# A change to a kernel

A Trainium2 kernel in raw Bass. Each change is traced through the code before it is run; then its result is given, and at the end why.

## The inputs

From the reference program:

~~~python
D_MODEL = 1024
BATCH = 1
SEQ = 256
DEPTH = 2
CHUNK = 64
Q_BLOCK = 128
CONV_WIDTH = 1024
CONV_GROUPS = 16
CONV_K = 3
MLA_HEADS = 16
QK_NOPE = 64
QK_ROPE = 32
V_DIM = 64
Q_LORA = 256
KV_LORA = 128
ROPE_THETA = 10000.0
N_BRANCH = 2
D_FF_DENSE = 2816
N_EXPERTS = 8
TOP_K = 2
D_FF_EXPERT = 1792
N_DENSE = (DEPTH + 1) // 2
N_MOE = DEPTH // 2
EPS = 1e-6
IN_SIZES = (CONV_WIDTH, CONV_WIDTH, CONV_WIDTH, Q_LORA, KV_LORA + QK_ROPE, N_BRANCH * D_MODEL)
IN_COLS = sum(IN_SIZES)
kernel_name = "hybrid_shortconv_mla_moe_trunk"
_drawn_inputs = setup_inputs
def setup_inputs(seed: int = 0) -> dict:
    key = jax.random.key(seed)
    ks = jax.random.split(key, 32)
    def nrm(k, shape, fan_in):
        return jax.random.normal(k, shape, jnp.float32) * (fan_in ** -0.5)
    def gain(k, shape):
        return 1.0 + 0.05 * jax.random.normal(k, shape, jnp.float32)
    x = jax.random.normal(ks[0], (BATCH, SEQ, D_MODEL), jnp.float32)
    offset = jax.random.randint(ks[1], (BATCH,), 0, 64, dtype=jnp.int32) * CHUNK
    positions = offset[:, None] + jnp.arange(SEQ, dtype=jnp.int32)[None, :]
    H = MLA_HEADS
    return {
        "x": x,
        "positions": positions,
        "norm_mix": gain(ks[2], (DEPTH, D_MODEL)),
        "w_in": nrm(ks[3], (DEPTH, D_MODEL, IN_COLS), D_MODEL),
        "b_gate": 0.02 * jax.random.normal(ks[4], (DEPTH, N_BRANCH * D_MODEL), jnp.float32),
        "conv_w": nrm(ks[5], (DEPTH, CONV_K, 1, CONV_WIDTH), CONV_K),
        "w_conv_out": nrm(ks[6], (DEPTH, CONV_WIDTH, D_MODEL), CONV_WIDTH),
        "norm_q": gain(ks[7], (DEPTH, Q_LORA)),
        "norm_kv": gain(ks[8], (DEPTH, KV_LORA)),
        "w_uq": nrm(ks[9], (DEPTH, Q_LORA, H * (QK_NOPE + QK_ROPE)), Q_LORA),
        "w_ukv": nrm(ks[10], (DEPTH, KV_LORA, H * (QK_NOPE + V_DIM)), KV_LORA),
        "w_attn_out": nrm(ks[11], (DEPTH, H * V_DIM, D_MODEL), H * V_DIM),
        "w_mix_out": nrm(ks[12], (DEPTH, D_MODEL, D_MODEL), D_MODEL),
        "norm_ffn": gain(ks[13], (DEPTH, D_MODEL)),
        "dense_w_gate": nrm(ks[14], (N_DENSE, D_MODEL, D_FF_DENSE), D_MODEL),
        "dense_w_up": nrm(ks[15], (N_DENSE, D_MODEL, D_FF_DENSE), D_MODEL),
        "dense_w_down": nrm(ks[16], (N_DENSE, D_FF_DENSE, D_MODEL), D_FF_DENSE),
        "router_w": nrm(ks[17], (N_MOE, D_MODEL, N_EXPERTS), D_MODEL),
        "moe_w_gate": nrm(ks[18], (N_MOE, N_EXPERTS, D_MODEL, D_FF_EXPERT), D_MODEL),
        "moe_w_up": nrm(ks[19], (N_MOE, N_EXPERTS, D_MODEL, D_FF_EXPERT), D_MODEL),
        "moe_w_down": nrm(ks[20], (N_MOE, N_EXPERTS, D_FF_EXPERT, D_MODEL), D_FF_EXPERT),
        "norm_final": gain(ks[21], (D_MODEL,)),
    }
def setup_inputs(seed=0):
    import zlib
    import numpy as np
    out = dict(_drawn_inputs(seed))
    spreads = {}
    factors = {'norm_q': 2.828, 'norm_kv': 3.466}
    for name, (base, spread) in spreads.items():
        noise = np.random.default_rng([zlib.crc32(name.encode()), seed]).standard_normal(out[name].shape)
        drawn = base * np.exp(spread * noise) if base else spread * noise
        out[name] = __import__('jax').numpy.asarray(drawn.astype(out[name].dtype))
    for name, factor in factors.items():
        out[name] = (out[name] * factor).astype(out[name].dtype)
    return out
~~~

## The kernel

This version passes the check below. Parts that the changes do not touch are left out, as marked.

~~~python
from contextlib import ExitStack
import concourse.bass as bass
import numpy as np
from concourse import mybir
F32 = mybir.dt.float32
F32R = mybir.dt.float32r
I32 = mybir.dt.int32
U32 = mybir.dt.uint32
ACT = mybir.ActivationFunctionType
ALU = mybir.AluOpType
AX = mybir.AxisListType.X
ds = bass.ds
P = 128
D = 1024
KC = D // P
S = 256
NT = S // P
DEPTH = 2
CHUNK = 64
CONV_K = 3
HEADS, NOPE, ROPE, VD = 16, 64, 32, 64
# ... lines 22 to 31 left out
NB = 512
# ... lines 33 to 35 left out
G_CHUNKS = ((0, 3), (3, 3), (6, 2))
COL_B, COL_C, COL_U, COL_LAT, COL_G = 0, D, 2 * D, 3 * D, 3 * D + LAT
BLK_LAT, BLK_CU, BLK_B, BLK_GATE0, BLK_UQ, BLK_UKV, BLK_CONV, BLK_GATE, BLK_CONV1, BLK_ATT, BLK_MIX, MIXER = (
# ... lines 39 to 42 left out
SLAB_SIZES = tuple(n * NB for _, n in G_CHUNKS)
# ... lines 44 to 67 left out
HALF = F_EXPERT // 2
HN, HK = HALF // 2, HALF // P
# ... lines 70 to 98 left out
def build_trunk(nc, x, positions, norm_mix, w_in, b_gate, conv_w, w_conv_out, norm_q, norm_kv, w_uq, w_ukv,
# ... lines 100 to 102 left out
    with ctx:
# ... lines 104 to 117 left out
        def sem(name):
            return ctx.enter_context(nc.semaphore(name))
# ... lines 120 to 123 left out
        aT_hi = place("aT_hi", [P, KC, S], F32R)
        aT_lo = place("aT_lo", [P, KC, S], F32R)
        ident = place("ident", [P, P])
# ... lines 127 to 129 left out
        COL_LAT_GAIN, COL_NORM = DEPTH * CONV_K * KC, DEPTH * (CONV_K * KC + LC)
        NCOL = COL_NORM + 2 * DEPTH * KC
        cols = place("cols", [P, NCOL])
# ... lines 133 to 142 left out
        gain0 = small[:, 52:52 + KC]
# ... lines 144 to 155 left out
        (proj, zT, q, k, v, sg_buf, hid_buf, hT_hi_buf, hT_lo_buf, rt, gain, sel, selT, slot_no, token_slot, chosen, tri, ones, tri_r, ones_r, counts, flag, iota_i, ang, turns, rowc, row0, pos_i, posf, freq) = regions(
# ... lines 157 to 166 left out
            [("ang", [P, 4, NT, RH]), ("turns", [P, 4, NT, RH]), ("rowc", [NCOL, P]), ("row0", [KC, P]),
             ("pos_i", [P, NT], I32), ("posf", [P, NT]), ("freq", [P, RH])])
        sg, hid = (b[:, 0:NT * HB].rearrange("p (t n) -> p t n", n=HB) for b in (sg_buf, hid_buf))
        hT_hi, hT_lo = (b[:, 0:HC * S].rearrange("p (c s) -> p c s", s=S) for b in (hT_hi_buf, hT_lo_buf))
# ... lines 171 to 173 left out
        acc = proj[:, 1, :, :].rearrange("p t (c s) -> p (t c) s", s=S)
        hT = mixed[:, :, :].rearrange("p t (c s) -> p (t c) s", s=S)
        bT_hi, bT_lo = place("bT_hi", [P, KC, S], F32R), place("bT_lo", [P, KC, S], F32R)
        p_buf, pT = place("p_buf", [P, 3 * P]), place("pT", [P, 3 * P])
        qkT, s_buf = mixed[:, 0, NB:2 * NB], mixed[:, 1, NB:NB + 3 * P]
        x_hiT, x_loT = (aT_hi, bT_hi), (aT_lo, bT_lo)
        rope_t = mixed[:, 0, :].rearrange("p (n h d) -> p n h d", n=4, h=HEADS)
        assert at[0] <= nc.sbuf_usable_end, at[0] - nc.sbuf_usable_end
# ... lines 182 to 199 stand in the diff
        lat_squared, lat_rstd_made, lat_scaled, lat_tr, lat_hi, lat_lo = (sem(n) for n in (
            "lat_squared", "lat_rstd_made", "lat_scaled", "lat_tr", "lat_hi", "lat_lo"))
        z_made, z_tr, z_in, b_tr, prod_made, prod_hi, prod_lo = (sem(n) for n in (
            "z_made", "z_tr", "z_in", "b_tr", "prod_made", "prod_hi", "prod_lo"))
        heads_ready, kv_act, qk_tr, qk_in, s_made, max_made, p_made, p_tr, p_in, o_made, o_in = (sem(n) for n in (
            "heads_ready", "kv_act", "qk_tr", "qk_in", "s_made", "max_made", "p_made", "p_tr", "p_in", "o_made", "o_in"))
        inv_made, gate_made, m_made = (sem(n) for n in ("inv_made", "gate_made", "m_made"))
        gu_made, silu_made, hid_made, hid_tr, hT_hi_made, hT_lo_made, h_new = (sem(n) for n in (
            "gu_made", "silu_made", "hid_made", "hid_tr", "hT_hi_made", "hT_lo_made", "h_new"))
        xn_hi_made, xn_lo_made, chosen_made, ranks_made, iota_made, flag_made, sel_made, x_hi_tr, x_lo_tr, x_hi_in, x_lo_in, selT_tr, selT_in, y_hi_made, y_lo_made, back_made = (
            sem(n) for n in ("xn_hi_made", "xn_lo_made", "chosen_made", "ranks_made", "iota_made", "flag_made", "sel_made", "x_hi_tr", "x_lo_tr",
                             "x_hi_in", "x_lo_in", "selT_tr", "selT_in", "y_hi_made", "y_lo_made", "back_made"))
        e_raw_in = [sem(f"e_raw_in{s}") for s in range(RAW_SLOTS)]
        e_hi_made, e_lo_made, e_used, e_silu_made, e_hid_made, e_hid_tr, e_hT_hi_made, e_hT_lo_made = (sem(n) for n in (
            "e_hi_made", "e_lo_made", "e_used", "e_silu_made", "e_hid_made", "e_hid_tr", "e_hT_hi_made", "e_hT_lo_made"))
        logits_made, lmax_made, lexp_made, rw_scaled, hT_act, hT_dve, ones_made, angle_made, sines_made = (sem(n) for n in (
            "logits_made", "lmax_made", "lexp_made", "rw_scaled", "hT_act", "hT_dve", "ones_made", "angle_made", "sines_made"))
        down_made, dve_link, pool_link, stored = (sem(n) for n in ("down_made", "dve_link", "pool_link", "stored"))
# ... lines 218 to 221 left out
        OUTS = 1 + PAIRS
        def by_dve(pair, t):
            return pair == PAIR_GATE0 or pair >= PAIR_GATE or (t == 0 and PAIR_UKV <= pair < PAIR_CONV)
        def wait_read(eng, L, pair, t):
            mine = [by_dve(p, t) == by_dve(pair, t) for p in range(PAIRS)]
# ... lines 227 to 234 stand in the diff
            else:
                eng.wait_ge(h_new, (4, 4 + 4 * EXPERTS)[N // 2 - 1])
        def tap_col(L, n, c):
            at_col = (L * CONV_K + n) * KC + c
            return cols[:, at_col:at_col + 1]
        def latent_gain_col(L, c):
            at_col = COL_LAT_GAIN + (2 * L + c if c < 2 else 2 * DEPTH + L)
            return cols[:, at_col:at_col + 1]
        FIRST = [(c, j, c - c0) for j, (c0, n) in enumerate(G_CHUNKS) for c in range(c0, c0 + n)]
        LAST_OF = {c0 + n - 1: j for j, (c0, n) in enumerate(G_CHUNKS)}
        def norm_gain_col(N, c):
            if N == 0:
                return gain0[:, c:c + 1]
            at_col = COL_NORM + (N % 2 * DEPTH + N // 2) * KC + c
            return cols[:, at_col:at_col + 1]
        def wait_out(eng, L, pair, t):
            if pair == PAIR_UKV and t == 1:
                pair, t = pair + 1, 0
            if t == 0:
                eng.wait_ge(out_made, OUTS * L + 1 + pair + 1)
            else:
                b, j = ((BLK_CU + pair, 2) if pair < PAIR_UQ else (BLK_UQ, pair - PAIR_UQ) if pair < PAIR_UKV else
                        (BLK_UKV, pair - PAIR_UKV - 1) if pair < PAIR_CONV else (BLK_CONV + pair - PAIR_CONV, 2))
                eng.wait_ge(used[j], MIX[L] + b + 1)
        def wait_pair_free(eng, L, pair, t):
            if pair >= 2:
                wait_read(eng, L, pair - 2, t)
# ... lines 262 to 268 left out
        def wait_x_read(eng, r, what):
            kind, n, q = what
            if kind == "hidden":
                eng.wait_ge(e_hT_lo_made, 2 * (STEPS * r + n) + q + 1)
            elif kind == "tokens_hi":
                eng.wait_ge(x_hi_in, 4 * (EXPERTS // 2 * r + n) + q + 1)
            elif kind == "tokens_lo":
                eng.wait_ge(x_lo_in, 4 * (EXPERTS // 2 * r + n) + q + 1)
            elif kind == "sel":
                eng.wait_ge(selT_in, EXPERTS // 2 * r + n + 1)
            else:
                eng.wait_ge(h_new, 4 + 4 * (EXPERTS * r + n) + q + 1)
        def second_round(eng, round_of, after=None):
            eng.wait_ge(flag_made, 1)
# ... lines 283 to 289 left out
        def _(sp):
            loaded_reg = sp.alloc_register("loaded")
            def load(b, j, first, parts, settled=False):
# ... lines 293 to 298 left out
                if settled or b >= 2:
                    sp.wait_ge(lo_made[j], b - 1)
                if settled or b >= 1:
                    sp.wait_ge(raw_in[j], loaded)
                for dst, src in parts:
                    sp.dma_start(dst, src).then_inc(raw_in[j], 16)
            def slot(b, j, n, width):
                return raw[:, b % 2, j, 0:n * width].rearrange("p (c n) -> p c n", n=width)
            def slab(b, first, w, col, width=NB):
                for j, (c0, n) in enumerate(G_CHUNKS):
                    load(b, j, first, [(slot(b, j, n, width), w[:, c0:c0 + n, col:col + width])])
# ... lines 310 to 317 left out
                load(b, 2, first, [(slot(b, 2, HC, D), w_down[:, ds(i * HC, HC), :])], True)
            def ffn(F, first, n, w_gate, w_up, w_down):
                gate_up(F, 0, first, w_gate, w_up, True)
                with sp.Fori(1, n) as i:
                    gate_up(F + i, i, first, w_gate, w_up, True)
# ... lines 323 to 335 stand in the diff
                    slab(B + BLK_LAT, B, w_in_c, COL_LAT, LAT)
                for s, col in enumerate((COL_C, COL_C + NB, COL_U, COL_U + NB, COL_B, COL_B + NB)):
                    slab(B + BLK_CU + s, B, w_in_c, col)
                slab(B + BLK_GATE0, B, w_in_c, COL_G)
                for j in range(3):
                    b = B + BLK_UQ
                    load(b, j, B, [(slot(b, j, 2, NB), chunks(w_uq[L])[:, :, j * NB:(j + 1) * NB])])
                for j, (c0, n) in enumerate(((0, 2), (2, 1), (3, 1))):
                    b = B + BLK_UKV
                    load(b, j, B, [(raw[:, b % 2, j, 0:n * NB], w_ukv[L][:, c0 * NB:(c0 + n) * NB])])
                slab(B + BLK_CONV, B, chunks(w_conv_out[L]), 0)
                for g in range(1, 4):
                    slab(B + GATE_BLK[g], B, w_in_c, COL_G + g * NB)
                slab(B + BLK_CONV1, B, chunks(w_conv_out[L]), NB)
# ... lines 350 to 355 left out
                else:
                    def expert_loads(r):
                        for i in range(PER_ROUND * r, PER_ROUND * (r + 1)):
                            _, k, n = GRANULES[i]
                            if RAW_BEFORE[i] is None:
                                s = (i + RAW_SLOTS // 2) % RAW_SLOTS
                                sp.wait_ge(lo_made[s % 6 // 2], MIX[1] + (BLK_MIX, BLK_MIX + 1)[s < RAW_SLOTS // 2] + 1)
                            else:
                                sp.wait_ge(e_lo_made, RAW_BEFORE[i] + 1)
                            if n < GU_N:
                                w, c, col = (moe_w_gate, moe_w_up)[n // KC][0], n % KC, k % 2 * HALF
                                src = w[k // 2, c * P:(c + 1) * P, col:col + HALF]
                            else:
                                row = ((k - 1) % 2 * HK + n - GU_N) * P
                                src = moe_w_down[0][(k - 1) // 2, row:row + P, :]
                            sp.dma_start(raw_of(i), src).then_inc(e_raw_in[i % RAW_SLOTS], 16)
                    expert_loads(0)
                    second_round(sp, expert_loads)
            for t in range(NT):
                sp.wait_ge(xs_made, t + 1)
                sp.dma_start(out[0, t * P:(t + 1) * P, :], xs[:, t, :]).then_inc(stored, 16)
            sp.wait_ge(stored, 16 * NT)
        @block.gpsimd
        def _(pool):
# ... lines 380 to 399 left out
            def norm_root(N):
                pool.wait_ge(sq_act, N + 1)
                pool.wait_ge(sq_dve, N + 1)
                link(pool.tensor_scalar(var, sq_sum, 1.0 / D, EPS, ALU.mult, ALU.add))
                pool.tensor_tensor(rstd[N], var, minus_half[:, 0:2], ALU.pow).then_inc(rstd_made, 1)
# ... lines 405 to 409 left out
            for L in range(DEPTH):
# ... lines 411 to 417 left out
                for n in range(2):
                    pool.tensor_tensor(lat_rstd[:, 2 * n:2 * n + 2], lat_rstd[:, 2 * n:2 * n + 2], rstd[2 * L],
                                       ALU.mult).then_inc(lat_rstd_made, 1)
                pool.wait_ge(o_made, HEADS * (L + 1))
                if L == 1:
                    pool.dma_start(gain[:, :], norm_final.partition_broadcast(P)).then_inc(gain_in, 16)
                    pool.iota(iota_i[:, :], pattern=[[1, S]], base=1, channel_multiplier=0).then_inc(iota_made, 1)
# ... lines 425 to 434 left out
        def _(act):
            def hi(b, j, n, first, settled=False):
                act.wait_ge(raw_in[j], raw_value(b, j, first))
                if settled or b >= 1:
                    reader, value = free_after(b, j) if isinstance(b, int) else (j, b)
                    act.wait_ge(used[reader], value)
                act.activation(w_hi[:, weight_slot(b, j), 0:n], raw[:, b % 2, j, 0:n], ACT.Copy).then_inc(hi_made[j], 1)
            def his(L, b):
                first = MIX[L] if b < MIXER else FFN[L]
                for j in range(3 if b < MIXER else 2):
                    hi(MIX[L] + b, j, mixer_sizes(b)[j], first)
            def square_tile(N):
                wait_residual(act, N)
                act.activation(xs[:, 0, :], h[:, 0, :], ACT.Square, accum_out=sq_sum[:, 0:1]).then_inc(sq_act, 1)
            def transposed_hi(use, dst, banks=range(4)):
                for n in banks:
# ... lines 451 to 461 stand in the diff
                for t in range(NT):
                    wait_out(act, L, pair, t)
                    act.activation(dst(t), bank[2 * (pair % 2) + t][:, :], ACT.Copy,
                                   scale=rstd[2 * L][:, t:t + 1] if pair < PAIR_UQ else 1.0).then_inc(act_out[t], 1)
            def mixer(L):
                B = MIX[L]
# ... lines 468 to 487 stand in the diff
                    for n, (a, b) in enumerate(((0, Q_LORA), (Q_LORA, Q_LORA + KV_LORA))):
                        act.activation(mixed[:, t, a:b], bank[B_LAT + t][:, a:b], ACT.Square, scale=rstd[2 * L][:, t:t + 1],
                                       accum_out=lat_sq[:, 2 * n + t:2 * n + t + 1]).then_inc(lat_squared, 1)
                for t in range(NT):
                    act.activation(mixed[:, t, LAT - ROPE:LAT], bank[B_LAT + t][:, LAT - ROPE:LAT], ACT.Copy,
                                   scale=rstd[2 * L][:, t:t + 1]).then_inc(lat_scaled, 1)
                act.wait_ge(lat_rstd_made, 2 * (L + 1))
                for t in range(NT):
                    for n, (a, b) in enumerate(((0, Q_LORA), (Q_LORA, Q_LORA + KV_LORA))):
                        act.activation(mixed[:, t, a:b], bank[B_LAT + t][:, a:b], ACT.Copy,
                                       scale=lat_rstd[:, 2 * n + t:2 * n + t + 1]).then_inc(lat_scaled, 1)
                for p in range(6):
                    if p < 5:
                        his(L, BLK_CU + p + 1)
# ... lines 502 to 505 left out
                    if p == 1:
                        for c in range(LC):
                            act.wait_ge(lat_tr, 2 * L + (1 if c < 2 else 2))
                            act.activation(lT_hi[:, c, :], bank[B_LT + c // 2][:, c % 2 * S:(c % 2 + 1) * S], ACT.Copy,
                                           scale=latent_gain_col(L, c)).then_inc(lat_hi, 1)
                    if p == 4:
                        for n in range(4):
                            act.wait_ge(z_tr, 4 * L + n + 1)
                            act.activation(zT[:, 2 * n:2 * n + 2, :], bank[B_T + n][:, :].rearrange("p (c s) -> p c s", s=S),
                                           ACT.Copy).then_inc(z_in, 1)
                hi(B + BLK_GATE0, 2, SLAB_SIZES[2], B)
                hi(B + BLK_UQ, 0, UQ_SIZES[0], B)
                for n in range(4):
                    act.wait_ge(prod_made, 4 * L + n + 1)
                    act.activation(bT_hi[:, 2 * n:2 * n + 2, :], acc[:, 2 * n:2 * n + 2, :], ACT.Copy).then_inc(prod_hi, 1)
# ... lines 521 to 526 left out
                for c in range(4):
                    wait_out(act, L, PAIR_UKV + c, 1)
                    src = bank[2 * ((PAIR_UKV + c) % 2) + 1][:, :].rearrange("p (h d) -> p h d", d=NOPE + VD)
                    act.activation(k[:, 1, :].rearrange("p (h d) -> p h d", d=QK)[:, 4 * c:4 * c + 4, 0:NOPE],
                                   src[:, :, 0:NOPE], ACT.Copy).then_inc(kv_act, 1)
                    act.activation(v[:, 1, :].rearrange("p (h d) -> p h d", d=VD)[:, 4 * c:4 * c + 4, :],
                                   src[:, :, NOPE:], ACT.Copy).then_inc(act_out[1], 1)
# ... lines 534 to 540 left out
                for n in range(HEADS + 3):
                    if n < HEADS:
# ... lines 543 to 545 left out
                        act.activation(qkT[0:QK, :], bank[B_QK][0:QK, :], ACT.Copy).then_inc(qk_in, 1)
# ... lines 547 to 555 left out
                    if 2 <= n <= HEADS + 1:
# ... lines 557 to 559 left out
                        act.activation(pT[:, :], bank[B_PT][:, 0:3 * P], ACT.Copy).then_inc(p_in, 1)
# ... lines 561 to 593 left out
            def residual_copies(banks):
                for n in banks:
                    act.wait_ge(tr_made, 28 + n + 1)
                    act.activation(hT[:, 2 * n:2 * n + 2, :], bank[B_T + n][:, :].rearrange("p (c s) -> p c s", s=S),
                                   ACT.Copy).then_inc(hT_act, 1)
# ... lines 599 to 605 left out
            def silu(F, fb):
                for t in range(NT):
                    act.wait_ge((gu_made, used[1])[t], (fb + 1, F + 1)[t])
                    act.activation(sg[:, t, :], bank[B_GU + t][:, 0:HB], ACT.Silu,
                                   scale=rstd[1][:, t:t + 1]).then_inc(silu_made, 1)
# ... lines 611 to 620 left out
            act.dma_start(rowc[0:COL_LAT_GAIN, :], conv_w.rearrange("l k o (c p) -> (l k o c) p", p=P)).then_inc(rows_in, 16)
            r = COL_LAT_GAIN
            for part in (norm_q, norm_kv, norm_mix, norm_ffn):
                n = DEPTH * part.shape[1] // P
                act.dma_start(rowc[r:r + n, :], part.rearrange("l (c p) -> (l c) p", p=P)).then_inc(rows_in, 16)
# ... lines 626 to 645 left out
            for t in range(NT):
                act.activation(xn_hi[:, t, :], h[:, t, :], ACT.Copy, scale=rstd[3][:, t:t + 1]).then_inc(xn_hi_made, 1)
            act.wait_ge(lmax_made, 1)
            for t in range(NT):
                act.activation(rt[:, t, 5, 0:1], rt[:, t, 4, 0:1], ACT.Exp, scale=rstd[3][:, t:t + 1]).then_inc(lexp_made, 1)
            def pair_hi(r, p, q, b):
                act.wait_ge(x_hi_tr, 4 * (EXPERTS // 2 * r + p) + q + 1)
                act.activation(x_hiT[p % 2][:, 2 * q:2 * q + 2, :], bank[b][:, :].rearrange("p (c s) -> p c s", s=S),
                               ACT.Copy).then_inc(x_hi_in, 1)
            def pair_lo(r, p, q, b):
                act.wait_ge(x_lo_tr, 4 * (EXPERTS // 2 * r + p) + q + 1)
                act.activation(x_loT[p % 2][:, 2 * q:2 * q + 2, :], bank[b][:, :].rearrange("p (c s) -> p c s", s=S),
                               ACT.Copy).then_inc(x_lo_in, 1)
            def sel_transposed(r, p, b):
                act.wait_ge(selT_tr, EXPERTS // 2 * r + p + 1)
                act.activation(selT[:, p % 2, :, :], bank[b][:, :].rearrange("p (x s) -> p x s", s=S), ACT.Copy).then_inc(selT_in, 1)
            def expert_silu(r, k):
                act.wait_ge(e_used, SEQ[r, k, KC - 1] + 1)
# ... lines 664 to 667 left out
            def hidden_hi_half(r, k, q, b):
                act.wait_ge(e_hid_tr, 2 * (STEPS * r + k) + q + 1)
                c0, c1 = ((0, 4), (4, HK))[q]
                act.activation(hT_hi_buf[:, c0 * P:c1 * P], bank[b][:, 0:(c1 - c0) * P], ACT.Copy).then_inc(e_hT_hi_made, 1)
            def output_hi(r, e):
                act.wait_ge(e_used, SEQ[r, 2 * e + 2, GU_N + HK - 1] + 1)
                for u in range(2):
                    act.activation(y_hi[:, u * NB:(u + 1) * NB], bank[B_Y[u]][:, :], ACT.Copy).then_inc(y_hi_made, 1)
# ... lines 676 to 707 left out
        def _(dve):
# ... lines 709 to 714 left out
            def lo(b, j, n):
                s = weight_slot(b, j)
                dve.wait_ge(hi_made[j], b + 1)
                dve.tensor_tensor(w_lo[:, s, 0:n], raw[:, b % 2, j, 0:n], w_hi[:, s, 0:n].bitcast(F32),
                                  ALU.subtract).then_inc(lo_made[j], 1)
            def los(L, b):
                for j in range(3 if b < MIXER else 2):
                    lo(MIX[L] + b, j, mixer_sizes(b)[j])
            def square_tile(N):
                wait_residual(dve, N)
                dve.tensor_tensor_reduce(out=xs[:, 1, :], in0=h[:, 1, :], in1=h[:, 1, :], scale=1.0, scalar=0.0,
                                         op0=ALU.mult, op1=ALU.add, accum_out=sq_sum[:, 1:2]).then_inc(sq_dve, 1)
            def scale_tokens(N):
                dve.wait_ge(rstd_made, N + 1)
                dve.wait_ge(gain_in, 16)
                for t in range(NT):
                    dve.scalar_tensor_tensor(out=xs[:, t, :], in0=h[:, t, :], scalar=rstd[N][:, t:t + 1], in1=gain[:, :],
                                             op0=ALU.mult, op1=ALU.mult).then_inc(xs_made, 1)
            def transposed_lo(use, dst, dst_hi, banks=range(4)):
                for n in banks:
# ... lines 735 to 745 stand in the diff
            def heads_of(t, d):
                return t.rearrange("p (h d) -> p h d", d=d)
            def rotary_table():
                dve.wait_ge(pos_in, 16 * NT)
                dve.wait_ge(consts_made, 1)
                link(dve.tensor_copy(posf[:, :], pos_i[:, :]))
                link(*[dve.tensor_scalar(turns[:, 0, t, :], freq[:, :], posf[:, t:t + 1], None, ALU.mult) for t in range(NT)])
# ... lines 753 to 757 left out
                link(dve.tensor_scalar(turns[:, 1], turns[:, 0], 1.0 / two_pi, magic, ALU.mult, ALU.add))
                link(dve.tensor_scalar(turns[:, 2], turns[:, 1], magic, None, ALU.subtract))
                for part in (part1, part2, part3):
                    link(dve.scalar_tensor_tensor(out=turns[:, 0], in0=turns[:, 2], scalar=-part, in1=turns[:, 0],
                                                  op0=ALU.mult, op1=ALU.add))
                link(dve.tensor_scalar(ang[:, 0], turns[:, 0], 3.1415925, -3.1415925, ALU.min, ALU.max))
                dve.tensor_scalar(ang[:, 1], ang[:, 0], 0.5, None, ALU.mult).then_inc(angle_made, 1)
                dve.wait_ge(sines_made, 1)
                dve.tensor_copy(sin[:, :, :], ang[:, 2])
                link(dve.tensor_tensor(turns[:, 3], ang[:, 3], ang[:, 3], ALU.mult))
# ... lines 768 to 774 stand in the diff
                dve.tensor_tensor(part, part, bank[2 * t + u][:, :], ALU.add).then_inc(h_new, 1)
            def mixer(L):
                B = MIX[L]
                def add_bias(g):
                    for t in range(NT):
                        wait_out(dve, L, GATE_PAIR[g], t)
                        part = gates[:, t, g * NB:(g + 1) * NB]
                        dve.scalar_tensor_tensor(out=part, in0=bank[2 * (GATE_PAIR[g] % 2) + t][:, :], scalar=rstd[2 * L][:, t:t + 1],
# ... lines 783 to 794 stand in the diff
                                in_row += 1
                                dve.wait_ge(first_hi, in_row)
# ... lines 797 to 813 stand in the diff
                link(dve.tensor_tensor(kt[0], k1, cos[:, :, :], ALU.mult), dve.tensor_tensor(kt[1], k2, sin[:, :, :], ALU.mult),
                     dve.tensor_tensor(kt[2], k1, sin[:, :, :], ALU.mult), dve.tensor_tensor(kt[3], k2, cos[:, :, :], ALU.mult))
                link(dve.tensor_tensor(k_rope[:, :, 0:RH], kt[0], kt[1], ALU.subtract),
                     dve.tensor_tensor(k_rope[:, :, RH:], kt[2], kt[3], ALU.add))
                for p in range(6):
                    if p < 5:
                        los(L, BLK_CU + p + 1)
                    if p == 1:
                        for c in range(LC):
                            dve.wait_ge(lat_hi, LC * L + (2 if c < 2 else 3))
                            dve.scalar_tensor_tensor(out=lT_lo[:, c, :], in0=bank[B_LT + c // 2][:, c % 2 * S:(c % 2 + 1) * S],
                                                     scalar=latent_gain_col(L, c),
                                                     in1=lT_hi[:, c, :].bitcast(F32), op0=ALU.mult,
                                                     op1=ALU.subtract).then_inc(lat_lo, 1)
                    if p == 3:
                        for t in range(NT):
                            wait_read(dve, L, PAIR_B - 1, t)
                            dve.tensor_tensor(proj[:, 0, t, :], proj[:, 0, t, :], proj[:, 1, t, :], ALU.mult).then_inc(z_made, 1)
# ... lines 832 to 843 left out
                for n in range(4):
                    part = acc[:, 2 * n:2 * n + 2, :]
                    dve.wait_ge(b_tr, 4 * L + n + 1)
                    dve.tensor_tensor(part, part, bank[B_T + n][:, :].rearrange("p (c s) -> p c s", s=S), ALU.mult).then_inc(prod_made, 1)
                for n in range(4):
                    part = acc[:, 2 * n:2 * n + 2, :]
                    dve.wait_ge(prod_hi, 4 * L + n + 1)
                    dve.tensor_tensor(bT_lo[:, 2 * n:2 * n + 2, :], part, bT_hi[:, 2 * n:2 * n + 2, :].bitcast(F32),
                                      ALU.subtract).then_inc(prod_lo, 1)
# ... lines 853 to 858 left out
                for c in range(4):
                    wait_out(dve, L, PAIR_UKV + c, 0)
                    src = heads_of(bank[2 * ((PAIR_UKV + c) % 2)][:, :], NOPE + VD)
                    link(dve.tensor_copy(heads_of(k[:, 0, :], QK)[:, 4 * c:4 * c + 4, 0:NOPE], src[:, :, 0:NOPE]))
                    dve.tensor_copy(heads_of(v[:, 0, :], VD)[:, 4 * c:4 * c + 4, :], src[:, :, NOPE:]).then_inc(dve_out[0], 1)
# ... lines 864 to 867 left out
                for t in range(NT):
# ... lines 869 to 878 left out
                    dve.tensor_tensor(q1, r[0], r[1], ALU.subtract).then_inc(heads_ready, 1)
                    dve.tensor_tensor(q2, r[2], r[3], ALU.add).then_inc(heads_ready, 1)
                los(L, BLK_GATE)
                for n in range(HEADS + 3):
# ... lines 883 to 895 left out
                    if n >= 3:
                        dve.wait_ge(o_made, HEADS * L + n - 2)
                        dve.wait_ge(inv_made, HEADS * L + n - 2)
                        for t in range(NT):
                            dve.tensor_scalar(xs[:, t, (n - 3) * VD:(n - 2) * VD], bank[B_O][:, t * VD:(t + 1) * VD],
                                              row_inv[(n - 1) % 2][:, t:t + 1], None, ALU.mult).then_inc(o_in, 1)
# ... lines 902 to 917 left out
                for t in range(NT):
                    wait_out(dve, L, PAIR_CONV1, t)
                    dve.tensor_tensor(mixed[:, t, NB:D], gates[:, t, NB:D], bank[2 * (PAIR_CONV1 % 2) + t][:, :],
                                      ALU.mult).then_inc(dve_out[t], 1)
# ... lines 922 to 937 left out
                def add_mixed(u):
                    for t in range(NT):
                        wait_out(dve, L, PAIR_MIX + u, t)
                        part = h[:, t, u * NB:(u + 1) * NB]
# ... lines 942 to 1022 left out
            def split_tokens(t):
                dve.wait_ge(xn_hi_made, t + 1)
                dve.scalar_tensor_tensor(out=xn_lo[:, t, :], in0=h[:, t, :], scalar=rstd[3][:, t:t + 1],
                                         in1=xn_hi[:, t, :].bitcast(F32), op0=ALU.mult, op1=ALU.subtract).then_inc(xn_lo_made, 1)
# ... lines 1027 to 1049 left out
            def output_lo(E):
                for u in range(2):
                    dve.wait_ge(y_hi_made, 2 * E + u + 1)
                    dve.tensor_tensor(y_lo[:, u * NB:(u + 1) * NB], bank[B_Y[u]][:, :], y_hi[:, u * NB:(u + 1) * NB].bitcast(F32),
                                      ALU.subtract).then_inc(y_lo_made, 1)
            def add_output(E, e, q, b):
                dve.wait_ge(back_made, 4 * E + q + 1)
                part = h[:, q // 2, q % 2 * NB:(q % 2 + 1) * NB]
                dve.scalar_tensor_tensor(out=part, in0=bank[b][:, :], scalar=expert_gate[:, q // 2, e:e + 1],
                                         in1=part, op0=ALU.mult, op1=ALU.add).then_inc(h_new, 1)
            def expert_hidden(r, k):
                for u in range(2):
                    part = slice(u * HN, (u + 1) * HN)
                    dve.wait_ge(e_silu_made, 2 * (STEPS * r + k) + u + 1)
                    dve.tensor_tensor(hid_buf[:, part], sg_buf[:, part], bank[B_UP[u]][:, 0:HN], ALU.mult).then_inc(e_hid_made, 1)
            def hidden_lo_half(r, k, q, b):
                dve.wait_ge(e_hT_hi_made, 2 * (STEPS * r + k) + q + 1)
                c0, c1 = ((0, 4), (4, HK))[q]
                dve.tensor_tensor(hT_lo_buf[:, c0 * P:c1 * P], bank[b][:, 0:(c1 - c0) * P],
                                  hT_hi_buf[:, c0 * P:c1 * P].bitcast(F32), ALU.subtract).then_inc(e_hT_lo_made, 1)
            def experts(r):
# ... lines 1071 to 1074 left out
                for q, b in enumerate(B_XLO):
                    dve.wait_ge(x_lo_tr, 4 * (EXPERTS // 2 * r) + q + 1)
                    dve.tensor_copy(x_loT[0][:, 2 * q:2 * q + 2, :], bank[b][:, :].rearrange("p (c s) -> p c s", s=S)).then_inc(x_lo_in, 1)
# ... lines 1078 to 1113 left out
        def _(pe):
# ... lines 1115 to 1122 left out
            def slab(L, b, pair, x_hi, x_lo, use=None, after_granule_0=None):
                for j, (c0, nc_) in enumerate(G_CHUNKS):
                    pe.wait_ge(lo_made[j], MIX[L] + b + 1)
                    by_chunk = use is not None and j < 2
                    order = [(c, t) for c in range(nc_) for t in range(NT)] if by_chunk else [
                        (c, t) for t in range(NT) for c in range(nc_)]
                    for c, t in order:
                        if use is not None and t == 0:
                            pe.wait_ge(tr_lo, 4 * use + (c0 + c) // 2 + 1)
                        if j == 0 and c == 0:
                            wait_pair_free(pe, L, pair, t)
                        last = product(bank[2 * (pair % 2) + t][:, :], tile(x_hi, c0 + c, t), tile(x_lo, c0 + c, t),
                                       w(L, j, c, NB, NB, w_hi), w(L, j, c, NB, NB, w_lo), c0 + c == 0, c0 + c == KC - 1)
                        if j == 2 and t == 0 and c == nc_ - 1:
                            last.then_inc(out_made, 1)
# ... lines 1138 to 1163 stand in the diff
                        wait_read(pe, L, PAIR_MIX + u, t)
                    transpose_tokens(lambda t: h[:, t, :], tr_made, (u,))
# ... lines 1166 to 1176 stand in the diff
                    for c in range(nc_):
                        if L == 0 and c0 + c in LAST_OF:
# ... lines 1179 to 1192 stand in the diff
                            if c0 + c == KC - 1 and t == 0:
                                last.then_inc(out_made, 1)
                    last.then_inc(used[j], 1)
                for p in range(6):
                    if p == 5:
# ... lines 1198 to 1201 left out
                    if L == 0 and p == 1:
                        pe.wait_ge(cols_made, 1)
                    slab(L, BLK_CU + p, PAIR_CU + p, aT_hi, aT_lo)
# ... lines 1205 to 1298 left out
                def half(src, u, sem_ready, value):
# ... lines 1300 to 1336 left out
            def down_tile(t, u, start, stop, x_hi=hT_hi, x_lo=hT_lo, s=2):
                for c in range(HC):
                    part = slice(c * D + u * NB, c * D + (u + 1) * NB)
                    last = product(bank[2 * t + u][:, :], tile(x_hi, c, t), tile(x_lo, c, t), w_hi[:, s, part], w_lo[:, s, part],
                                   start and c == 0, stop and c == HC - 1)
                return last
            def last_down(F, fb):
                last_tile = (False, True, hT_last_hi, hT_last_lo, weight_slot(F, 2))
                pe.wait_ge(hT_lo_made, fb + 1)
                pe.wait_ge(lo_made[2], F + 1)
                for t in range(NT):
                    last = down_tile(t, 0, *last_tile)
# ... lines 1349 to 1355 stand in the diff
                hidden_transposes(fb - 1)
                gate_up(F, fb, 1)
                down(F - 1, fb - 1, start)
            pe.wait_ge(ident_made, 1)
            mixer(0)
            F = FFN[0]
            for j in range(2):
                pe.wait_ge(tr_lo, 12 + 2 * j + 2)
# ... lines 1364 to 1410 left out
            def bring_back(r, e, q, b):
# ... lines 1412 to 1416 left out
                pe.matmul(bank[b][:, :], tokens, y_lo[:, u * NB:(u + 1) * NB], start=False, stop=True).then_inc(back_made, 1)
# ... lines 1418 to 1422 left out
            def gate_up_granule(r, k, n):
# ... lines 1424 to 1434 left out
                for u in range(2):
                    part = slice(u * HN, (u + 1) * HN)
# ... lines 1437 to 1439 left out
            def down_granule(r, k, n):
# ... lines 1441 to 1446 left out
                part = slice(c * P, (c + 1) * P)
# ... lines 1448 to 1513 left out
~~~

## The check

Each version is built for the chip and then run in the instruction-level simulator with its race detector on. The run must end, and the outputs must be finite and agree with the reference within bounds. A version can fail by a data race, a semaphore race, a deadlock, NaN or inf, wrong values, a read of memory that it has not written, or a refusal by the build. The simulator fills memory that was never written with NaN and refuses most reads of bytes that still belong to an earlier tile.

## Change 1, to the kernel above

~~~diff
--- before.py
+++ after.py
@@ -182,18 +182,20 @@
         bank = [ctx.enter_context(nc.psum_tensor(f"bank{i}", [P, NB], F32)) for i in range(8)]
         B_QK, B_S, B_PT, B_O = 4, 5, 6, 7
         B_T = 4
+        T_FIRST, T_MIXER1 = (0, 1, 2, 3), (6, 7, 6, 7)
         B_LAT, B_LT = 4, 6
         raw_in = [sem(f"raw_in{j}") for j in range(3)]
         hi_made = [sem(f"hi_made{j}") for j in range(3)]
         lo_made = [sem(f"lo_made{j}") for j in range(3)]
         used = [sem(f"used{j}") for j in range(3)]
-        h_in = [sem(f"h_in{t}") for t in range(NT)]
+        h_in = [sem(f"h_in{u}") for u in range(2)]
         rows_in, gain_in, bias_in, router_in, pos_in = (sem(n) for n in (
             "rows_in", "gain_in", "bias_in", "router_in", "pos_in"))
         ident_made, consts_made, cols_tr, cols_made = (sem(n) for n in ("ident_made", "consts_made", "cols_tr", "cols_made"))
         row0_in, gain0_tr, gain0_made, first_hi, first_lo = (sem(n) for n in (
             "row0_in", "gain0_tr", "gain0_made", "first_hi", "first_lo"))
         first_in = [sem(f"first_in{c}") for c in range(KC)]
+        first_aT_hi, first_aT_lo = sem("first_aT_hi"), sem("first_aT_lo")
         sq_act, sq_dve, rstd_made, xs_made = (sem(n) for n in ("sq_act", "sq_dve", "rstd_made", "xs_made"))
         tr_made, tr_hi, tr_lo = (sem(n) for n in ("tr_made", "tr_hi", "tr_lo"))
         out_made, act_out, dve_out = sem("out_made"), [sem("act_out0"), sem("act_out1")], [sem("dve_out0"), sem("dve_out1")]
@@ -227,8 +229,8 @@
             eng.wait_ge((dve_out if by_dve(pair, t) else act_out)[t], sum(mine) * L + sum(mine[:pair + 1]))
         def wait_residual(eng, N):
             if N == 0:
-                for t in range(NT):
-                    eng.wait_ge(h_in[t], 16)
+                for u in range(2):
+                    eng.wait_ge(h_in[u], 16)
             elif N % 2:
                 for t in range(NT):
                     wait_read(eng, N // 2, PAIRS - 1, t)
@@ -323,13 +325,17 @@
                     down(F + i - 1, i - 1, first, w_down)
                 down(F + n - 1, n - 1, first, w_down)
             sp.dma_start(row0[:, :], norm_mix[0].rearrange("(c p) -> c p", p=P)).then_inc(row0_in, 16)
-            for t in range(NT):
-                sp.dma_start(h[:, t, :], x[0, t * P:(t + 1) * P, :]).then_inc(h_in[t], 16)
+            def input_half(u):
+                part = slice(u * NB, (u + 1) * NB)
+                sp.dma_start(h[:, :, part], x[0].rearrange("(t p) d -> p t d", p=P)[:, :, part]).then_inc(h_in[u], 16)
+            input_half(0)
             for L in range(DEPTH):
                 B = MIX[L]
                 w_in_c = chunks(w_in[L])
                 if L == 0:
                     for c, j, at_c in FIRST:
+                        if c == 2:
+                            input_half(1)
                         sp.dma_start(raw[:, 0, j, at_c * LAT:(at_c + 1) * LAT], w_in_c[:, c, COL_LAT:COL_LAT + LAT]).then_inc(
                             raw_in[LAST_OF[c]] if c in LAST_OF else first_in[c], 16)
                 else:
@@ -451,11 +457,11 @@
                     act.wait_ge(tr_made, 4 * use + n + 1)
                     act.activation(dst[:, 2 * n:2 * n + 2, :], bank[B_T + n][:, :].rearrange("p (c s) -> p c s", s=S),
                                    ACT.Copy).then_inc(tr_hi, 1)
-            def residual_hi(N, use, halves=(), banks=()):
-                for n in banks or (n for u in halves for n in (2 * u, 2 * u + 1)):
+            def residual_hi(N, use, halves, at_bank=(4, 5, 6, 7)):
+                for n in (n for u in halves for n in (2 * u, 2 * u + 1)):
                     act.wait_ge(tr_made, 4 * use + n + 1)
                     for x in range(2):
-                        last = act.activation(aT_hi[:, 2 * n + x, :], bank[B_T + n][:, x * S:(x + 1) * S], ACT.Copy,
+                        last = act.activation(aT_hi[:, 2 * n + x, :], bank[at_bank[n]][:, x * S:(x + 1) * S], ACT.Copy,
                                               scale=norm_gain_col(N, 2 * n + x))
                     last.then_inc(tr_hi, 1)
             def out_copy(L, pair, dst):
@@ -468,20 +474,26 @@
                 if L == 0:
                     act.wait_ge(gain0_made, 1)
                     for n in range(4):
-                        residual_hi(0, 0, banks=(n,))
                         for c, j, at_c in FIRST[2 * n:2 * n + 2]:
+                            if c % 2 == 0:
+                                act.wait_ge(tr_made, n + 1)
+                            act.activation(aT_hi[:, c, :], bank[T_FIRST[n]][:, c % 2 * S:(c % 2 + 1) * S], ACT.Copy,
+                                           scale=norm_gain_col(0, c)).then_inc(tr_hi if c % 2 else first_aT_hi, 1)
                             act.wait_ge(raw_in[LAST_OF[c]] if c in LAST_OF else first_in[c], 16)
                             act.activation(w_hi[:, j, at_c * LAT:(at_c + 1) * LAT], raw[:, 0, j, at_c * LAT:(at_c + 1) * LAT],
                                            ACT.Copy).then_inc(hi_made[LAST_OF[c]] if c in LAST_OF else first_hi, 1)
+                    hi(B + BLK_CU, 0, SLAB_SIZES[0], B)
                     square_tile(0)
+                    for j in (1, 2):
+                        hi(B + BLK_CU, j, SLAB_SIZES[j], B)
                     act.wait_ge(angle_made, 1)
                     act.activation(ang[:, 2:4, :, :], ang[:, 0:2, :, :], ACT.Sin).then_inc(sines_made, 1)
                 else:
-                    residual_hi(2, 4, (0,))
+                    residual_hi(2, 4, (0,), T_MIXER1)
                     hi(B, 2, LAT_SIZES[2], B)
-                    residual_hi(2, 4, (1,))
+                    residual_hi(2, 4, (1,), T_MIXER1)
                     square_tile(2)
-                his(L, BLK_CU)
+                    his(L, BLK_CU)
                 act.wait_ge(rstd_made, 2 * L + 1)
                 for t in range(NT):
                     act.wait_ge((out_made, used[2])[t], (OUTS * L + 1, MIX[L] + BLK_LAT + 1)[t])
@@ -735,11 +747,11 @@
                     dve.wait_ge(tr_hi, 4 * use + n + 1)
                     dve.tensor_tensor(dst[:, 2 * n:2 * n + 2, :], bank[B_T + n][:, :].rearrange("p (c s) -> p c s", s=S),
                                       dst_hi[:, 2 * n:2 * n + 2, :].bitcast(F32), ALU.subtract).then_inc(tr_lo, 1)
-            def residual_lo(N, use, halves=(), banks=()):
-                for n in banks or (n for u in halves for n in (2 * u, 2 * u + 1)):
+            def residual_lo(N, use, halves, at_bank=(4, 5, 6, 7)):
+                for n in (n for u in halves for n in (2 * u, 2 * u + 1)):
                     dve.wait_ge(tr_hi, 4 * use + n + 1)
                     for x in range(2):
-                        last = dve.scalar_tensor_tensor(out=aT_lo[:, 2 * n + x, :], in0=bank[B_T + n][:, x * S:(x + 1) * S],
+                        last = dve.scalar_tensor_tensor(out=aT_lo[:, 2 * n + x, :], in0=bank[at_bank[n]][:, x * S:(x + 1) * S],
                                                         scalar=norm_gain_col(N, 2 * n + x),
                                                         in1=aT_hi[:, 2 * n + x, :].bitcast(F32), op0=ALU.mult, op1=ALU.subtract)
                     last.then_inc(tr_lo, 1)
@@ -768,7 +780,7 @@
                 link(dve.tensor_scalar(cos[:, :, :], turns[:, 3], -2.0, 1.0, ALU.mult, ALU.add))
             def channel_constants():
                 dve.wait_ge(cols_tr, 1)
-                dve.tensor_copy(cols[:, :], bank[2][:, 0:NCOL]).then_inc(cols_made, 1)
+                dve.tensor_copy(cols[:, :], bank[7][:, 0:NCOL]).then_inc(cols_made, 1)
             def add_down(t, u):
                 dve.wait_ge((down_made, used[2])[u], (1, FFN[0] + DENSE)[u])
                 part = h[:, t, u * NB:(u + 1) * NB]
@@ -783,12 +795,15 @@
                                                  in1=part, op0=ALU.mult, op1=ALU.add).then_inc(dve_out[t], 1)
                 if L == 0:
                     dve.wait_ge(gain0_tr, 1)
-                    dve.tensor_copy(gain0, bank[0][:, 0:KC]).then_inc(gain0_made, 1)
+                    dve.tensor_copy(gain0, bank[6][:, 0:KC]).then_inc(gain0_made, 1)
                     dve.wait_ge(gain0_made, 1)
                     in_row = 0
                     for n in range(4):
-                        residual_lo(0, 0, banks=(n,))
                         for c, j, at_c in FIRST[2 * n:2 * n + 2]:
+                            dve.wait_ge(tr_hi if c % 2 else first_aT_hi, n + 1)
+                            dve.scalar_tensor_tensor(out=aT_lo[:, c, :], in0=bank[T_FIRST[n]][:, c % 2 * S:(c % 2 + 1) * S],
+                                                     scalar=norm_gain_col(0, c), in1=aT_hi[:, c, :].bitcast(F32),
+                                                     op0=ALU.mult, op1=ALU.subtract).then_inc(tr_lo if c % 2 else first_aT_lo, 1)
                             if c in LAST_OF:
                                 dve.wait_ge(hi_made[j], 1)
                             else:
@@ -797,17 +812,20 @@
                             part = slice(at_c * LAT, (at_c + 1) * LAT)
                             dve.tensor_tensor(w_lo[:, j, part], raw[:, 0, j, part], w_hi[:, j, part].bitcast(F32),
                                               ALU.subtract).then_inc(lo_made[j] if c in LAST_OF else first_lo, 1)
+                    lo(B + BLK_CU, 0, SLAB_SIZES[0])
                     square_tile(0)
+                    lo(B + BLK_CU, 1, SLAB_SIZES[1])
                     channel_constants()
                     rotary_table()
+                    lo(B + BLK_CU, 2, SLAB_SIZES[2])
                 else:
-                    residual_lo(2, 4, (0,))
+                    residual_lo(2, 4, (0,), T_MIXER1)
                     for t in range(NT):
                         add_down(t, 1)
                     lo(B, 2, LAT_SIZES[2])
-                    residual_lo(2, 4, (1,))
+                    residual_lo(2, 4, (1,), T_MIXER1)
                     square_tile(2)
-                los(L, BLK_CU)
+                    los(L, BLK_CU)
                 dve.wait_ge(lat_scaled, 6 * L + 2)
                 k1, k2 = mixed[:, :, LAT - ROPE:LAT - RH], mixed[:, :, LAT - RH:LAT]
                 kt = [rope_k[:, n, :, :] for n in range(4)]
@@ -1138,26 +1156,20 @@
                     last.then_inc(used[j], 1)
                     if j == 0 and after_granule_0 is not None:
                         after_granule_0()
-            def transpose_tokens(src, use, halves=(0, 1)):
+            def transpose_tokens(src, use, halves=(0, 1), at_bank=(4, 5, 6, 7)):
                 for u in halves:
                     for n in (2 * u, 2 * u + 1):
                         for c in (2 * n, 2 * n + 1):
                             for t in range(NT):
-                                last = pe.transpose(bank[B_T + n][:, (c % 2) * S + t * P:(c % 2) * S + (t + 1) * P],
+                                last = pe.transpose(bank[at_bank[n]][:, (c % 2) * S + t * P:(c % 2) * S + (t + 1) * P],
                                                     src(t)[:, c * P:(c + 1) * P], ident[:, :])
                         last.then_inc(use, 1)
             def keep_busy(b, n):
                 for _ in range(n):
                     pe.transpose(bank[b][:, 0:P], ident[:, :], ident[:, :])
-            def transpose_input():
-                for t in range(NT):
-                    pe.wait_ge(h_in[t], 16)
-                    for n in range(4):
-                        for c in (2 * n, 2 * n + 1):
-                            last = pe.transpose(bank[B_T + n][:, (c % 2) * S + t * P:(c % 2) * S + (t + 1) * P],
-                                                h[:, t, c * P:(c + 1) * P], ident[:, :])
-                        if t == NT - 1:
-                            last.then_inc(tr_made, 1)
+            def transpose_input(u):
+                pe.wait_ge(h_in[u], 16)
+                transpose_tokens(lambda t: h[:, t, :], tr_made, (u,), T_FIRST)
             def residual_half(L, u):
                 def transposes():
                     for t in range(NT):
@@ -1166,11 +1178,11 @@
                 return transposes
             def mixer(L):
                 if L == 0:
-                    keep_busy(3, 8)
+                    keep_busy(7, 8)
                     pe.wait_ge(row0_in, 16)
-                    pe.transpose(bank[0][:, 0:KC], row0[:, :], ident[0:KC, 0:KC]).then_inc(gain0_tr, 1)
-                    transpose_input()
-                    keep_busy(3, 6)
+                    pe.transpose(bank[6][:, 0:KC], row0[:, :], ident[0:KC, 0:KC]).then_inc(gain0_tr, 1)
+                    transpose_input(0)
+                    keep_busy(7, 8)
                 for j, (c0, nc_) in enumerate(G_CHUNKS):
                     if L:
                         pe.wait_ge(lo_made[j], MIX[L] + BLK_LAT + 1)
@@ -1179,14 +1191,20 @@
                             pe.wait_ge(lo_made[j], 1)
                         elif L == 0:
                             pe.wait_ge(first_lo, c0 + c + 1 - j)
-                        if L == 0 and c0 + c == 3:
+                        if L == 0 and c0 + c == 2:
+                            transpose_input(1)
+                        if L == 0 and c0 + c == 4:
                             pe.wait_ge(rows_in, 16 * 5)
-                            pe.transpose(bank[2][:, 0:NCOL], rowc[:, :], ident[0:NCOL, 0:NCOL]).then_inc(cols_tr, 1)
+                            pe.transpose(bank[7][:, 0:NCOL], rowc[:, :], ident[0:NCOL, 0:NCOL]).then_inc(cols_tr, 1)
                         if L and c0 + c == 2:
                             pe.wait_ge(h_new, 4)
-                            transpose_tokens(lambda t: h[:, t, :], tr_made, (1,))
-                        for n in ((0, 1) if c0 + c == 0 else ((c0 + c) // 2,)):
-                            pe.wait_ge(tr_lo, 16 * L + n + 1)
+                            transpose_tokens(lambda t: h[:, t, :], tr_made, (1,), T_MIXER1)
+                        if L == 0 and c0 + c == 1:
+                            pe.wait_ge(gain0_made, 1)
+                        if L == 0 and (c0 + c) % 2 == 0:
+                            pe.wait_ge(first_aT_lo, (c0 + c) // 2 + 1)
+                        else:
+                            pe.wait_ge(tr_lo, 16 * L + (c0 + c) // 2 + 1)
                         for t in range(NT):
                             last = product(bank[B_LAT + t][:, 0:LAT], tile(aT_hi, c0 + c, t), tile(aT_lo, c0 + c, t),
                                            w(L, j, c, LAT, LAT, w_hi), w(L, j, c, LAT, LAT, w_lo), c0 + c == 0, c0 + c == KC - 1)
@@ -1349,7 +1367,7 @@
                 last.then_inc(down_made, 1)
                 down_tile(0, 1, *last_tile)
                 pe.wait_ge(h_new, 2)
-                transpose_tokens(lambda t: h[:, t, :], tr_made, (0,))
+                transpose_tokens(lambda t: h[:, t, :], tr_made, (0,), T_MIXER1)
                 down_tile(1, 1, *last_tile).then_inc(used[2], 1)
             def ffn_step(F, fb, start):
                 gate_up(F, fb, 0)
~~~

### Trace

1. Hunks in order.
- New `T_FIRST` (banks 0-3), `T_MIXER1` (6,7,6,7); `h_in` counts column halves; new `first_aT_hi`, `first_aT_lo`.
- `wait_residual(0)`: waits on both halves.
- SP: `x` loaded as two column halves, the second before weight chunk 2.
- ACT `residual_hi`: takes `at_bank`.
- ACT mixer: layer 0 copies `aT_hi` per chunk from banks 0-3, `BLK_CU` his spread out; layer 1 reads `T_MIXER1`.
- DVE `residual_lo`: takes `at_bank`.
- `channel_constants`: reads bank 7.
- DVE mixer: `gain0` from bank 6, `aT_lo` per chunk.
- DVE: `BLK_CU` los spread out; layer 1 reads `T_MIXER1`.
- PE: `transpose_tokens` takes `at_bank`; `transpose_input(u)` per half.
- PE mixer start: `keep_busy` on bank 7, gain transposed into bank 6.
- PE latent loop: half 1 transposed at chunk 2, `cols` into bank 7 at chunk 4, new waits on `aT_lo`.
- `last_down`: half 0 into banks 6, 7.

2. Input load. Source and destination are both `[128, 2, 512]`; partition is dim 0 and the last dim is contiguous. Each `h_in[u]` has one DMA, so 16 means landed. PE waits `h_in[u]` before transposing chunks 4u..4u+3, which are columns 512u..512u+511. Both squares wait on both halves. Closed.

3. Layer 0, `tr_made` counts. Half 0 raises it to 1, 2 (banks 0, 1) and half 1 to 3, 4 (banks 2, 3). The total stays 4; `tr_hi` and `tr_lo` each get four increments, on odd c. Later offsets such as `16 * L` hold.

4. Layer 0, ACT against DVE on one bank. Take n = 0, bank 0.
- ACT: `act.wait_ge(tr_made, 1)`, reads `bank[0][:, 0:256]`, increments `first_aT_hi` to 1.
- ACT: waits `first_in[0]` ≥ 16, copies `w_hi`, increments `first_hi` to 1.
- ACT, c = 1: reads `bank[0][:, 256:512]` with no wait in front, increments `tr_hi`.
- DVE, c = 0: `dve.wait_ge(first_aT_hi, 1)`, reads `bank[0][:, 0:256]`.

Does anything order DVE's c = 0 read against ACT's c = 1 read? DVE waits only for ACT's c = 0 instruction. Between its two bank reads ACT waits only on a DMA semaphore, which carries nothing from DVE. `first_aT_lo` is waited on by PE alone. So two engines read bank 0, all 128 partitions, unordered. The Trainium skill, "PSUM — Partial Sum Buffer", states that two engines on one bank × quadrant collide, ScalarE read with VectorE read included, even at disjoint columns. The old code avoided this: `residual_hi` incremented `tr_hi` on `last`, after both halves, and `residual_lo` waited for that. The same gap recurs for n = 1 (bank 1, c = 2 against 3), n = 2 and n = 3 (bank 3, c = 6 against 7). This is a PSUM bank conflict in the first instructions of layer 0.

5. Deadlock in layer 0? PE chunk 0 waits `first_lo` ≥ 1 and `first_aT_lo` ≥ 1; both need only half 0. At chunk 2, PE waits `lo_made[0]` ≥ 1 before `transpose_input(1)`. That comes from DVE's c = 2 weights, which need `first_aT_hi` ≥ 2 and `tr_made` ≥ 2, from half 0. Chunk 4 waits `first_lo` ≥ 4+1−1 = 4: increments come from c = 0, 1, 3, 4, and c = 4 needs `tr_made` ≥ 3, issued at chunk 2. Chunk 7 waits `lo_made[2]` and `tr_lo` ≥ 4, both made at c = 7. No cycle there.

6. Spread `BLK_CU` copies. `hi(1, 0)` waits on a `used` value chosen by `free_after`, whose lines are left out. For block 0 the `used[j]` increments come from the latent loop, which needs nothing from ACT or DVE after c = 7. `angle_made` comes from `rotary_table`, after `lo(…, 1)`, which needs `hi(…, 1)`; ACT issues that before `wait_ge(angle_made, 1)`. DVE's `sines_made` wait follows ACT's `hi(…, 2)`, which waits only on DMA and PE. `lo(…, 2)` comes last. No cycle shows in the printed lines.

7. Banks 6 and 7 in layer 0. Bank 6: PE writes, `gain0_tr`, DVE reads, `gain0_made`. PE waits `gain0_made` at chunk 1, ahead of the `B_LT` transposes. Bank 7: `keep_busy` writes, then the `cols` transpose; the Trainium skill, "TensorE: Matmul & The Clock Gate", states that matmuls start and end in program order. DVE reads after `cols_tr`. PE waits `cols_made` at p = 1, before slab 1; the latent transposes themselves are left out.

8. Banks 0-3 reused by slabs. Pair 0 writes banks 0, 1 after PE has waited `tr_lo` ≥ 4. That is DVE's last read (c = 7); it follows DVE's earlier reads on an in-order queue, and ACT's reads through `tr_hi` ≥ 4. Closed by the wait at chunk 7. Latent products write banks 4, 5, now free of the input transposes in layer 0.

9. Layer 1, banks 6 and 7 used twice. Half 0 (n = 0, 1) goes to banks 6, 7 with `tr_made` 17, 18; ACT then DVE read them, giving `tr_lo` 17, 18. At chunk 2, half 1 overwrites banks 6, 7. In the latent loop, PE's waits on `tr_lo` and `h_new` before that point:
- chunk 0: `tr_lo` ≥ 16+0+1 = 17;
- chunk 1: `tr_lo` ≥ 16+0+1 = 17;
- chunk 2: `pe.wait_ge(h_new, 4)`, then the transposes; `tr_lo` ≥ 18 is waited only afterwards.

Is DVE's read of bank 7 (n = 1) ordered before the overwrite? DVE runs `residual_lo(2, 4, (0,))` and then `add_down(t, 1)` for both tiles, which raise `h_new` from 2 to 4. The VectorE queue is strict FIFO, so `h_new` ≥ 4 comes from instructions behind those reads, and the reads came after `tr_hi` 18. The `h_new` wait covers it. The dropped chunk-0 wait for 18 guarded bank 5 against the latent product, and no transpose lands in bank 5 now.

10. `last_down` writes banks 6, 7 after `hT_lo_made` ≥ fb+1 and `h_new` ≥ 2. The old code wrote banks 4, 5 here. `B_GU` and the hidden-transpose banks are left out. A gate/up reader finishes before its hidden tile is transposed and split, so the `hT_lo_made` wait follows it. The prior readers of banks 4, 5, written at layer 1 chunk 0, sit behind the same wait.

11. Operand legality. New ACT and DVE instructions take one PSUM tensor input, fp32, with a `[P, 1]` SBUF scalar. `gain0` is written before ACT's and DVE's `gain0_made` waits. Two more semaphores are small against the 256 on the core, of which some are reserved.

12. Weighing. Counts, loads and layer 1 close. The fault found is step 4: DVE's read of `bank[0][:, 0:256]` and ACT's read of `bank[0][:, 256:512]` have no order in either direction, on every schedule, and likewise on banks 1-3. The values would be right if the accesses missed each other in time. The remaining doubt is whether the detector treats read against read at disjoint columns as a conflict. The forecast is a PSUM bank conflict early in layer 0.

Verdict before the run: it fails with a data race (chance of passing: 22 in 100).

### Result

The version failed with a data race.

~~~text
PsumBankConflict: PSUM bank conflict (core 0): DVE READ(bank0) and the earlier Activation READ(bank0) both use PSUM bank 0, partitions 0-31, and nothing orders them: the earlier instruction is Activation instruction #9 and engine DVE is only synchronized with Activation instructions through #7.
Prior Instruction I-2149 : ACT Activation out=[dt.float32r@aT_hi_53_set+256:[[2048, 128], [1, 256]]] in=[dt.float32@bank0_set+256:[[512, 128], [1, 256]], 0, dt.float32@small_64_set+53:[[64, 128], [1, 1]], 0] func=ActivationFunctionType.Copy  update:S[tr_hi]++1
Current Instruction I-5874 : DVE TensorScalarPtr wait:S[first_aT_hi]>=1 out=[dt.float32r@aT_lo_54_set:[[2048, 128], [1, 256]]] in=[dt.float32@bank0_set:[[512, 128], [1, 256]], dt.float32@small_64_set+52:[[64, 128], [1, 1]], dt.float32@aT_hi_53_set:[[2048, 128], [1, 256]]] op0=AluOpType.mult reverse0=False op1=AluOpType.subtract reverse1=False apply_transpose=False is_tensor_scalar_addr=False is_scalar_tensor_tensor=True is_tensor_tensor_scan=False negate_second_output=False  update:S[first_aT_lo]++1
~~~

## Trying a fix

Step 4 found this. On bank0, ACT instruction #9, the c = 1 read updating `tr_hi`, is unordered with DVE's c = 0 read, synchronized only through #7. ACT must await `first_aT_lo` before each odd read; the loop mends all four banks while keeping per-chunk copies.

~~~diff
--- before.py
+++ after.py
@@ -476,6 +476,5 @@
                     for n in range(4):
                         for c, j, at_c in FIRST[2 * n:2 * n + 2]:
-                            if c % 2 == 0:
-                                act.wait_ge(tr_made, n + 1)
+                            act.wait_ge(first_aT_lo if c % 2 else tr_made, n + 1)
                             act.activation(aT_hi[:, c, :], bank[T_FIRST[n]][:, c % 2 * S:(c % 2 + 1) * S], ACT.Copy,
                                            scale=norm_gain_col(0, c)).then_inc(tr_hi if c % 2 else first_aT_hi, 1)
~~~

On bank n the reads become ACT even, DVE even, ACT odd, DVE odd, each behind the previous one. DVE's even copy needs only earlier ACT work, so the new wait closes no cycle, and DVE alone raises `first_aT_lo` in order. No count or space changes. The remaining risk is a hidden fault: `cols` or `gain0` in banks 7 and 6 against latent transposes, or the early `BLK_CU` copies against left-out lines. Chance of passing: 84 in 100.

The patched version passed the check.

The run confirms that the wait on `first_aT_lo` cures the conflict on all four banks; the patched version was not run on a chip. It gives up the overlap of ACT's odd copy with DVE's even one on a bank. The forecast's "needs only earlier ACT work" is too narrow: DVE first waits on PE's `gain0_tr`, but ACT has passed `gain0_made` by then. Its named risks rested on left-out lines; none showed.

## Why change 1 failed

The rule is stated by the Trainium skill, "PSUM — Partial Sum Buffer": two engines may not use one bank × quadrant at once, read against read and disjoint columns included. Before the change, `last.then_inc(tr_hi, 1)` came after both ACT reads of a bank, and `residual_lo` waited for that.

By that page a chip is harmed too when the reads overlap: `PSUM_COLLISION`, status 1004, wrong data read (not run).

The trace in hindsight. Step 4 decided it, down to the pair of reads. The result settles the doubt in step 12: the detector does count read against read at disjoint columns as a conflict. The same gap on banks 1-3 follows from the code; the failing message shows bank 0 alone. Step 6 (`free_after`), step 7 (the latent transposes) and step 10 (`B_GU`, the hidden-transpose banks) rested on left-out lines; the pass of the patched version showed no fault there. Steps 8 and 9 leaned on VectorE queue order. No second fault appeared.

To carry over. When a change makes the hand-over from one engine to another finer than one PSUM bank × quadrant, check whether the first engine's next read or write there can run beside the access that it has released on the second. Signal after the first engine's last access there, make the first engine wait for the second before its next access, or give each piece its own bank or quadrant.
